# Modulation blocks 16 to 39 computed as rows with column-tiled matmuls, then turned back into columns

A Trainium2 kernel in raw Bass, reviewed for correctness before it was run.

## The reference

~~~python
import jax, jax.numpy as jnp
from jax import lax
import numpy as np
D_MODEL = 1024
BATCH = 1
SEQ = 128
DEPTH = 1
DEC_BATCH = 1
DEC_SEQ = 512
PAST_LEN = 128
GRID_W = 64
D_RNN = 1024
RNN_HEADS = 16
RNN_HB = D_RNN // RNN_HEADS
CONV_W = 4
RG_C = 8.0
D_POOL = 512
POOL_WINDOWS = (2, 4, 8, 16)
POOL_GROUPS = 4
POOL_GW = D_POOL // POOL_GROUPS
D_IN = 2 * D_RNN + D_POOL + 2 * D_MODEL
PEER_HEADS = 8
PEER_DKEY = 256
PEER_DHALF = PEER_DKEY // 2
N_KEYS = 128
N_EXPERTS = N_KEYS * N_KEYS
PEER_TOPK = 16
PEER_BLOCK = 128
EPS = 1e-6
POS_BASE = 10000.0
kernel_name = 'hybrid_rglru_pool_peer_flow_step'
def rmsnorm(x, g):
    xf = x.astype(jnp.float32)
    y = xf * lax.rsqrt(jnp.mean(xf * xf, axis=-1, keepdims=True) + EPS)
    return (y * g.astype(jnp.float32)).astype(x.dtype)
def grid_pos_embed(n_tokens, dtype):
    rows = n_tokens // GRID_W
    nq = D_MODEL // 4
    omega = 1.0 / (POS_BASE ** (jnp.arange(nq, dtype=jnp.float32) / nq))
    r = jnp.broadcast_to(jnp.arange(rows, dtype=jnp.float32)[:, None], (rows, GRID_W)).reshape(-1)
    col = jnp.broadcast_to(jnp.arange(GRID_W, dtype=jnp.float32)[None, :], (rows, GRID_W)).reshape(-1)
    er = r[:, None] * omega[None, :]
    ec = col[:, None] * omega[None, :]
    return jnp.concatenate([jnp.sin(er), jnp.cos(er), jnp.sin(ec), jnp.cos(ec)], axis=-1).astype(dtype)
def dwconv_centred(x, w, b):
    L = x.shape[1]
    xp = jnp.pad(x, ((0, 0), (CONV_W // 2, CONV_W - 1 - CONV_W // 2), (0, 0)))
    out = b
    for k in range(CONV_W):
        out = out + xp[:, k:k + L] * w[k]
    return out
def blockdiag(x, w, b):
    xh = x.reshape(x.shape[0], x.shape[1], RNN_HEADS, RNN_HB)
    return jnp.einsum('blhi,hij->blhj', xh, w).reshape(x.shape) + b
def linear_scan(a, b, h0):
    b = b.at[:, 0].add(a[:, 0] * h0)
    def combine(e1, e2):
        a1, b1 = e1
        a2, b2 = e2
        return a1 * a2, a2 * b1 + b2
    _, h = lax.associative_scan(combine, (a, b), axis=1)
    return h
def rglru_dir(x, wa, ba, wx, bx, lam, h0, reverse):
    xf = x.astype(jnp.float32)
    r = jax.nn.sigmoid(blockdiag(xf, wa.astype(jnp.float32), ba.astype(jnp.float32)))
    i = jax.nn.sigmoid(blockdiag(xf, wx.astype(jnp.float32), bx.astype(jnp.float32)))
    log_a = RG_C * r * jax.nn.log_sigmoid(lam.astype(jnp.float32))
    a = jnp.exp(log_a)
    bterm = jnp.sqrt(-jnp.expm1(2.0 * log_a)) * (i * xf)
    h0f = h0.astype(jnp.float32)
    if reverse:
        h = jnp.flip(linear_scan(jnp.flip(a, 1), jnp.flip(bterm, 1), h0f), 1)
        h_last = h[:, 0]
    else:
        h = linear_scan(a, bterm, h0f)
        h_last = h[:, -1]
    return h.astype(x.dtype), h_last.astype(x.dtype)
def pool_mix(x, pool_w, pool_b, pool_scale):
    B, L, _ = x.shape
    xf = x.astype(jnp.float32)
    cs = jnp.concatenate([jnp.zeros((B, 1, D_POOL), jnp.float32), jnp.cumsum(xf, axis=1)], axis=1)
    t = jnp.arange(L)
    outs = []
    for gi, w in enumerate(POOL_WINDOWS):
        lo = jnp.clip(t - w // 2, 0, L)
        hi = jnp.clip(t + w // 2, 0, L)
        csg = cs[..., gi * POOL_GW:(gi + 1) * POOL_GW]
        cnt = (hi - lo).astype(jnp.float32)[None, :, None]
        outs.append((csg[:, hi] - csg[:, lo]) / cnt)
    pooled = (jnp.concatenate(outs, axis=-1) - xf).astype(x.dtype)
    pg = pooled.reshape(B, L, POOL_GROUPS, POOL_GW)
    y = jnp.einsum('blgi,gij->blgj', pg, pool_w).reshape(B, L, D_POOL) + pool_b
    return y * pool_scale
def mixer(h, w_in, conv_w, conv_b, rg_wa, rg_ba, rg_wx, rg_bx, rg_lambda,
          w_up_rnn, pool_w, pool_b, pool_scale, w_up_pool, w_o, h0f, h0b):
    proj = h @ w_in
    s1, s2, s3, s4 = D_RNN, 2 * D_RNN, 2 * D_RNN + D_POOL, 2 * D_RNN + D_POOL + D_MODEL
    xr, yr, xp, ga, gb = proj[..., :s1], proj[..., s1:s2], proj[..., s2:s3], proj[..., s3:s4], proj[..., s4:]
    xr = dwconv_centred(xr, conv_w, conv_b)
    hf, sf = rglru_dir(xr, rg_wa[0], rg_ba[0], rg_wx[0], rg_bx[0], rg_lambda[0], h0f, False)
    hb, sb = rglru_dir(xr, rg_wa[1], rg_ba[1], rg_wx[1], rg_bx[1], rg_lambda[1], h0b, True)
    branch_a = ((hf + hb) * jax.nn.gelu(yr)) @ w_up_rnn
    branch_b = pool_mix(xp, pool_w, pool_b, pool_scale) @ w_up_pool
    merged = jax.nn.sigmoid(ga) * branch_a + jax.nn.sigmoid(gb) * branch_b
    return merged @ w_o, jnp.stack([sf, sb], axis=1)
def peer(h, wq, keys, u_tab, v_tab):
    B, L, D = h.shape
    T = B * L
    xt = h.reshape(T, D)
    q = (xt @ wq).reshape(T, PEER_HEADS, 2, PEER_DHALF)
    s = jnp.einsum('thpd,hpnd->thpn', q, keys).astype(jnp.float32)
    v1, i1 = lax.top_k(s[:, :, 0], PEER_TOPK)
    v2, i2 = lax.top_k(s[:, :, 1], PEER_TOPK)
    cand = (v1[..., :, None] + v2[..., None, :]).reshape(T, PEER_HEADS, PEER_TOPK * PEER_TOPK)
    sc, ci = lax.top_k(cand, PEER_TOPK)
    e = (jnp.take_along_axis(i1, ci // PEER_TOPK, axis=-1) * N_KEYS
         + jnp.take_along_axis(i2, ci % PEER_TOPK, axis=-1))
    g = jax.nn.softmax(sc, axis=-1).astype(h.dtype)
    nb = T // PEER_BLOCK
    hk = PEER_HEADS * PEER_TOPK
    def block(args):
        xb, eb, gbk = args
        ub = jnp.take(u_tab, eb, axis=0)
        act = jax.nn.gelu(jnp.einsum('cd,ced->ce', xb, ub))
        vb = jnp.take(v_tab, eb, axis=0)
        return jnp.einsum('ce,ced->cd', gbk * act, vb)
    out = lax.map(block, (xt.reshape(nb, PEER_BLOCK, D), e.reshape(nb, PEER_BLOCK, hk),
                          g.reshape(nb, PEER_BLOCK, hk)))
    return out.reshape(B, L, D)
def trunk_layer(x, mod, h0f, h0b, norm1_g, norm2_g, w_in, conv_w, conv_b, rg_wa, rg_ba, rg_wx, rg_bx,
                rg_lambda, w_up_rnn, pool_w, pool_b, pool_scale, w_up_pool, w_o,
                peer_wq, peer_keys, peer_u, peer_v):
    sh1, sc1, g1, sh2, sc2, g2 = jnp.split(mod.astype(x.dtype), 6, axis=-1)
    h = rmsnorm(x, norm1_g) * (1 + sc1) + sh1
    m, st = mixer(h, w_in, conv_w, conv_b, rg_wa, rg_ba, rg_wx, rg_bx, rg_lambda,
                  w_up_rnn, pool_w, pool_b, pool_scale, w_up_pool, w_o, h0f, h0b)
    x = x + g1 * m
    h = rmsnorm(x, norm2_g) * (1 + sc2) + sh2
    x = x + g2 * peer(h, peer_wq, peer_keys, peer_u, peer_v)
    return x, st
def setup_inputs(seed: int = 0) -> dict:
    key = jax.random.key(seed)
    ks = jax.random.split(key, 32)
    f32 = jnp.float32
    def nrm(k, shape, scale):
        return jax.random.normal(k, shape, f32) * scale
    a8 = jax.random.uniform(ks[14], (DEPTH, 2, D_RNN), f32, 0.9, 0.999)
    sig = a8 ** (1.0 / RG_C)
    rg_lambda = jnp.log(sig) - jnp.log1p(-sig)
    return {
        'x_prompt': nrm(ks[0], (BATCH, SEQ, D_MODEL), 1.0),
        'x_sample': nrm(ks[1], (DEC_BATCH, DEC_SEQ, D_MODEL), 1.0),
        'state_rglru': nrm(ks[2], (DEC_BATCH, DEPTH, 2, D_RNN), 0.5),
        'c': nrm(ks[3], (DEC_BATCH, D_MODEL), 1.0),
        'c_ctx': nrm(ks[4], (D_MODEL,), 1.0),
        'norm1_g': 1.0 + nrm(ks[5], (DEPTH, D_MODEL), 0.02),
        'norm2_g': 1.0 + nrm(ks[6], (DEPTH, D_MODEL), 0.02),
        'w_mod': nrm(ks[7], (DEPTH, D_MODEL, 6 * D_MODEL), D_MODEL ** -0.5),
        'b_mod': nrm(ks[8], (DEPTH, 6 * D_MODEL), 0.01),
        'w_in': nrm(ks[9], (DEPTH, D_MODEL, D_IN), D_MODEL ** -0.5),
        'conv_w': nrm(ks[10], (DEPTH, CONV_W, D_RNN), CONV_W ** -0.5),
        'conv_b': nrm(ks[11], (DEPTH, D_RNN), 0.01),
        'rg_wa': nrm(ks[12], (DEPTH, 2, RNN_HEADS, RNN_HB, RNN_HB), RNN_HB ** -0.5),
        'rg_ba': nrm(ks[13], (DEPTH, 2, D_RNN), 0.01),
        'rg_wx': nrm(ks[15], (DEPTH, 2, RNN_HEADS, RNN_HB, RNN_HB), RNN_HB ** -0.5),
        'rg_bx': nrm(ks[16], (DEPTH, 2, D_RNN), 0.01),
        'rg_lambda': rg_lambda,
        'w_up_rnn': nrm(ks[17], (DEPTH, D_RNN, D_MODEL), D_RNN ** -0.5),
        'pool_w': nrm(ks[18], (DEPTH, POOL_GROUPS, POOL_GW, POOL_GW), POOL_GW ** -0.5),
        'pool_b': nrm(ks[19], (DEPTH, D_POOL), 0.01),
        'pool_scale': 1.0 + nrm(ks[20], (DEPTH, D_POOL), 0.02),
        'w_up_pool': nrm(ks[21], (DEPTH, D_POOL, D_MODEL), D_POOL ** -0.5),
        'w_o': nrm(ks[22], (DEPTH, D_MODEL, D_MODEL), D_MODEL ** -0.5),
        'peer_wq': nrm(ks[23], (DEPTH, D_MODEL, PEER_HEADS * PEER_DKEY), D_MODEL ** -0.5),
        'peer_keys': nrm(ks[24], (DEPTH, PEER_HEADS, 2, N_KEYS, PEER_DHALF), PEER_DHALF ** -0.5),
        'peer_u': nrm(ks[25], (DEPTH, N_EXPERTS, D_MODEL), D_MODEL ** -0.5),
        'peer_v': nrm(ks[26], (DEPTH, N_EXPERTS, D_MODEL), 1.0),
        'final_g': 1.0 + nrm(ks[27], (D_MODEL,), 0.02),
    }
def reference(x_prompt, x_sample, state_rglru, c, c_ctx, norm1_g, norm2_g, w_mod, b_mod, w_in,
              conv_w, conv_b, rg_wa, rg_ba, rg_wx, rg_bx, rg_lambda, w_up_rnn, pool_w, pool_b,
              pool_scale, w_up_pool, w_o, peer_wq, peer_keys, peer_u, peer_v, final_g):
    xc = x_prompt
    xs = x_sample + grid_pos_embed(x_sample.shape[1], x_sample.dtype)[None]
    new_states = []
    for l in range(DEPTH):
        mod_ctx = (jax.nn.silu(c_ctx) @ w_mod[l] + b_mod[l])[None, None, :]
        mod_lat = (jax.nn.silu(c) @ w_mod[l] + b_mod[l])[:, None, :]
        h0 = jnp.zeros((xc.shape[0], D_RNN), xc.dtype)
        xc, st = trunk_layer(xc, mod_ctx, h0, h0, norm1_g[l], norm2_g[l], w_in[l], conv_w[l], conv_b[l],
                             rg_wa[l], rg_ba[l], rg_wx[l], rg_bx[l], rg_lambda[l], w_up_rnn[l], pool_w[l],
                             pool_b[l], pool_scale[l], w_up_pool[l], w_o[l], peer_wq[l], peer_keys[l],
                             peer_u[l], peer_v[l])
        new_states.append(st)
        xs, _ = trunk_layer(xs, mod_lat, state_rglru[:, l, 0], state_rglru[:, l, 1], norm1_g[l], norm2_g[l],
                            w_in[l], conv_w[l], conv_b[l], rg_wa[l], rg_ba[l], rg_wx[l], rg_bx[l],
                            rg_lambda[l], w_up_rnn[l], pool_w[l], pool_b[l], pool_scale[l], w_up_pool[l],
                            w_o[l], peer_wq[l], peer_keys[l], peer_u[l], peer_v[l])
    y_prompt = rmsnorm(xc, final_g)
    y_sample = rmsnorm(xs, final_g)
    new_state_rglru = jnp.stack(new_states, axis=1)
    return (y_prompt, y_sample, new_state_rglru)
_drawn_inputs = setup_inputs
def setup_inputs(seed=0):
    import zlib
    import numpy as np
    out = dict(_drawn_inputs(seed))
    spreads = {}
    factors = {'rg_ba': 32.162,
     'rg_bx': 16.334,
     'pool_b': 4.361,
     'pool_scale': 3.482,
     'final_g': 29.426,
     'conv_b': 2.73}
    for name, (base, spread) in spreads.items():
        noise = np.random.default_rng([zlib.crc32(name.encode()), seed]).standard_normal(out[name].shape)
        drawn = base * np.exp(spread * noise) if base else spread * noise
        out[name] = __import__('jax').numpy.asarray(drawn.astype(out[name].dtype))
    for name, factor in factors.items():
        out[name] = (out[name] * factor).astype(out[name].dtype)
    return out
~~~

## The kernel before

This version passed the check below.

Parts that the change does not touch are left out, as marked.

~~~python
import concourse.bass as bass
from concourse import mybir
D = 1024
KC = D // 128
TA, TB = 128, 512
T = TA + TB
HALF = T // 2
NT = T // 128
HEADS, TOPK, NKEY = 8, 16, 128
SLOTS = HEADS * TOPK
EPS = 1e-6
RAW, SPL, SBANKS = 4, 2, 2
GAP = 3
W = TA + GAP + TB + 1
WH = W // 2
PADX = 16
PW = PADX + TA + PADX + TB + PADX
BIG = -3.0e38
UR, VR = 8, 4
KS = 32
TD = TB - KS
C0 = TA + KS
U1, U2 = 68, 60
NG = SLOTS + KS * SLOTS // 128
D1 = 88
KEPT = 48
PAIRS = 112
V_N1, V_N2, V_BMOD, V_CW, V_CB, V_BA, V_BX, V_LAM, V_PB, V_PS, V_FG, V_ST, V_END = (
    0, 8, 16, 64, 96, 104, 120, 136, 152, 156, 160, 168, 184)
NB = 112
NE = 128
B_U, B_V = NB, NB + NE
# ... lines 33 to 42 left out
def beside(m):
# ... lines 44 to 47 left out
    return [("yr", 7), ("gb", 7)] if m == 6 else [("upp", 6), ("upp", 7)]
def after(name, m):
    if name == "ga":
        return [14 + m] if m >= 2 else []
    if name == "upr":
        return [22 + m]
    if name == "wo":
        return [30 + 2 * m, 31 + 2 * m] if m < 2 else [32 + m]
    return []
def stream():
    out = [("mod", m) for m in range(RAW)]
    for name, m in products():
        out.append((name, m))
        out += [("mod", n) for n in after(name, m)]
        if (name, m) == ("wq", 1):
            out += [("mod", 40 + n) for n in range(8)]
    return out
G = {p: n for n, p in enumerate(products())}
POS = {p: n for n, p in enumerate(stream())}
def dram_block(name, m):
    if name == "mod":
        return m if m < 16 else 36 + 8 * ((m - 16) // 4) + 2 * ((m - 16) % 4) + 1
    base, step = {"xp": (16, 1), "xr": (20, 1), "yr": (28, 1), "ga": (36, 8), "upr": (38, 8), "gb": (40, 8),
                  "upp": (42, 8), "wo": (100, 1), "wq": (108, 1)}[name]
    return base + step * m
P_U = len(G)
P_V = P_U + NE
N_PAIR = P_U // 2
MODC = 416
def MODB(m):
    return 0 if 30 <= m < 40 else 1
S_H1, S_PB, S_A, S_MG, S_H2, S_END = 0, 8, 12, 20, 28, 36
def hold(eng, sem, value, settled):
    eng.wait_ge(sem, value)
    eng.sem_inc(settled, 1)
class Chain:
    def __init__(self, eng, sem, settled):
        self.eng, self.sem, self.settled, self.total, self.base, self.n, self.looping = eng, sem, settled, 0, 0, 0, False
# ... lines 86 to 89 left out
    def leave(self, times):
        assert self.n == self.per, (self.n, self.per)
        self.total += times * self.per
        self.base, self.n, self.looping = self.total, 0, False
    def link(self, ins):
        ins.then_inc(self.sem, 1)
        self.n += 1
    def wait(self):
        if isinstance(self.base, int):
            self.eng.wait_ge(self.sem, self.base + self.n)
        else:
            hold(self.eng, self.sem, self.base + self.n, self.settled)
    def step(self, ins):
        self.link(ins)
        self.wait()
def build(nc, xT, posT, cT, vecs_d, iota_d, invc_d, gw_d, pw_d, keys_d, wblk, ublk, u_tab, v_tab, ident_d, iota128_d, gel_d, gate_d, yT, st_out):
    f32, f32r, u32, bf16 = mybir.dt.float32, mybir.dt.float32r, mybir.dt.uint32, mybir.dt.bfloat16
    ALU, ACT, AX = mybir.AluOpType, mybir.ActivationFunctionType, mybir.AxisListType
    ds = bass.ds
    keep = []
    def sb(name, shape, dt=f32):
        g = nc.sbuf_tensor(name, shape, dt)
# ... lines 112 to 117 left out
    def sem(name):
        return nc.semaphore(name).__enter__()
# ... lines 120 to 204 left out
    CI = sb("CI", [128, 3, SLOTS], u32)
# ... lines 206 to 210 left out
    SC = sb("SC", [128, NT * SLOTS])
# ... lines 212 to 216 left out
    E = sb("E", [128, NG], u32)
# ... lines 218 to 224 left out
    ohB = sb("ohB", [128, 2, 4, 128])
    ohA = sb("ohA", [128, 2, 4, 128])
    acc, acc2 = htok, htok2
    P = [nc.psum_tensor(f"P{b}", [128, 2, 512], f32).__enter__() for b in range(4)]
    gate_flat = gate_d.rearrange("(c q) a b -> c (q a b)", c=8)
    gate_in = gate_flat.rearrange("c (p m) -> c p m", p=128)
    gate_out = gate_flat.rearrange("c (p n t) -> c p n t", p=128, n=NKEY)
    x_park = gate_flat[7].rearrange("(p m) -> p m", p=128)[:, 0:KC * T].rearrange("p (k t) -> p k t", k=KC)
    def row(n):
        return rows[:, n, :] if n < VR else rowsX[:, n - VR, :]
    rrow = P[2][:, :, :].rearrange("p a n -> p (a n)")[:, 0:T]
    last_tiles = ((0, 0), (KS, 128 - KS), (C0, 0), (C0 + 128, 0), (384, KS), (512, 0))
    names = ("x_ld x_pk x_up c_ld pos_ld small_ld keys_ld x_sv x_re tb_ready x_ready ones_ready csig_ready c_ready sq_done sq_used ms_ready std_ready norm_t "
             "hF_ready hi_ready lo_ready prod_done xpp_ready pooled_ready poolmm_done py_ready sp_e sp_ready "
             "conv_done gates_done sig_done gates_act dir_done a_ready merged_ready score_done S_ready "
             "head_done scm_ready exp_ready tr_done htok_ready e_ready row_free act_ready gel_ready acc_ready "
             "accT_done x3_ready y_ready y_st st_st st_ready dve_c act_c mod_ready pool_held dve_held "
             "w_hi act_held eg_ready gel_free bank_free gmm_done oh_ready sm_ready tr2_done wf_ready "
             "whi_ready wlo_ready same_ready sum_done hi_first rinv_ready rrow_done val_done ctx_ready accS_done pairs_ready ctx_sum crow_mm crow_ready crow_tr mod_read").split()
    gel_st = [sem(f"gel_st{j}") for j in range(2)]
    gate_st = [sem(f"gate_st{j}") for j in range(2)]
    gs_ld = [sem(f"gs_ld{j}") for j in range(4)]
    gt_ld = [sem(f"gt_ld{j}") for j in range(2)]
    s = {n: sem(n) for n in names}
    raw_ld = [sem(f"raw_ld{j}") for j in range(RAW)]
    raw_used = [sem(f"raw_used{j}") for j in range(RAW)]
    psum_free = [sem(f"psum_free{j}") for j in range(4)]
    mod_ld = [sem(f"mod_ld{j}") for j in range(6)]
    row_ld = [sem(f"row_ld{j}") for j in range(UR)]
    block = nc.Block().__enter__()
    crow = gygb[0:2, :, :].rearrange("p k t -> p (k t)")[:, 0:16 * 128]
    def col(j):
        return vecs[:, j:j + 1]
    def vcol(j, n=1):
        return vecs[:, ds(j, n)]
    NSMALL = 5
    def used(eng, name, m):
        pos = POS[name, m]
        eng.wait_ge(raw_used[pos % RAW], pos // RAW)
    def evicted(eng, name, m):
        g = G[name, m]
# ... lines 266 to 278 left out
    def _(sp_):
        sp_.dma_start(cvec[:, :], cT).then_inc(s["c_ld"], 16)
        sp_.dma_start(vecs[:, :], vecs_d).then_inc(s["c_ld"], 16)
        sp_.dma_start(ident[:, :], ident_d).then_inc(s["c_ld"], 16)
        for n, (name, m) in enumerate(stream()):
            if n == RAW:
                for b in range(12):
                    if b == 4:
                        sp_.dma_start(x[:, :, :], xT).then_inc(s["x_ld"], 16)
                        sp_.dma_start(tb[:, :, 0:TB], posT).then_inc(s["pos_ld"], 16)
                    sp_.dma_start(modraw[:, b, :], wblk[dram_block("mod", RAW + b), :, :]).then_inc(mod_ld[b // 2], 16)
            if n == 6:
                for dst, src in ((invc[:, :, :], invc_d), (poolw[:, :, :], pw_d), (gw[:, :, :], gw_d),
# ... lines 292 to 304 left out
            if RAW <= n < 2 * RAW:
                sp_.wait_ge(s["crow_mm"], (n - RAW) // 2 + 1)
            elif n >= RAW:
                sp_.wait_ge(raw_used[j], n // RAW - 1)
            kk = 512 if name == "upp" else D
            sp_.dma_start(raw[:, j, 0:kk], wblk[dram_block(name, m), :, 0:kk]).then_inc(raw_ld[j], 16)
        with sp_.Fori(0, NE // RAW) as i:
            for j in range(RAW):
                sp_.wait_ge(raw_used[j], i + B_U // RAW - 1)
                sp_.dma_start(raw[:, j, :], ublk[ds(i * RAW + j, 1), :, :].rearrange("a p n -> (a p) n")
                              ).then_inc(raw_ld[j], 16)
        def value_block(i, j):
            sp_.wait_ge(raw_used[j], i + B_V // RAW - 1)
            sp_.dma_start(raw[:, j, :], v_tab[ds(i * (RAW * 128) + j * 128, 128), :]).then_inc(raw_ld[j], 16)
        def gate_block(i, j):
            sp_.dma_start(gsr[:, j, :], gel_d[ds(i * 4 + j, 1), :, 0:TD].rearrange("a p n -> (a p) n")
# ... lines 321 to 364 left out
    def _(pool):
        def high_of(name, m):
            g, n = G[name, m], POS[name, m]
            pool.wait_ge(raw_ld[n % RAW], n // RAW * 16 + 16)
            pool.tensor_copy(wHi[:, g % 2, :], raw[:, n % RAW, :]).then_inc(s["hi_first"], 1)
        def low_of(name, m):
            g, r, kk = G[name, m], POS[name, m] % RAW, 512 if name == "upp" else D
            if g < 2:
                pool.wait_ge(s["hi_first"], g + 1)
            else:
                pool.wait_ge(s["w_hi"], g + 1)
            pool.tensor_tensor(wLo[:, g % 2, 0:kk], raw[:, r, 0:kk], wHi[:, g % 2, 0:kk].bitcast(f32),
                               ALU.subtract).then_inc(raw_used[r], 1)
        def low(i, per, n):
            pool.wait_ge(s["w_hi"], i * per + (P_U + n + 1))
            pool.tensor_tensor(wLo[:, n % 2, :], raw[:, n % 4, :], wHi[:, n % 2, :].bitcast(f32),
                               ALU.subtract).then_inc(raw_used[n % 4], 1)
        for name, m in products():
            if G[name, m] < 2:
                high_of(name, m)
            low_of(name, m)
        def indices(i, per, col, buf, at, n, count, last=True):
            pool.tensor_copy(Eg[:, buf, at:at + n], E[:, ds(col, n)]).then_inc(s["eg_ready"], 1)
            if last:
# ... lines 389 to 420 left out
        for k in (0, 2):
            pool.wait_ge(s["sq_done"], 2 * KC + k + 2)
            pool.tensor_tensor(hs[:, k, C0:T], hs[:, k, C0:T], hs[:, k + 1, C0:T], ALU.add).then_inc(s["pairs_ready"], 1)
    @block.tensor
    def _(pe):
        def cols(t2, k, h):
            return t2[:, k, h * HALF:(h + 1) * HALF]
        def product(name, m, hi, lo, kk=KC, settled=None):
# ... lines 429 to 432 left out
            for k in range(kk):
# ... lines 434 to 436 left out
                for a, (w_, xs) in enumerate(((wHi, (hi, lo)), (wLo, (hi,)))):
                    for b, x_ in enumerate(xs):
                        for h in range(2):
                            last = nc.tensor.matmul(P[g % 2][:, h, 0:HALF], w_[:, g % 2, k * 128:(k + 1) * 128],
                                                    cols(x_, k, h), start=(st and a == 0 and b == 0),
                                                    stop=(k == kk - 1 and a == 1))
            last.then_inc(s["prod_done"], 1)
        def norm_sum(n):
            pe.wait_ge(s["sq_used"], (n + 1) * KC)
            for h in range(2):
                last = nc.tensor.matmul(P[2][:, h, 0:HALF], ones[:, :], rstd[:, h * HALF:(h + 1) * HALF],
                                        start=True, stop=True)
            last.then_inc(s["sum_done"], 1)
        def modulation(m):
            n = POS["mod", m]
            pe.wait_ge(raw_ld[n % RAW], n // RAW * 16 + 16)
            for k in range(KC):
                last = nc.tensor.matmul(P[3][:, MODB(m), MODC + m * 2:MODC + m * 2 + 2], raw[:, n % RAW, k * 128:(k + 1) * 128],
                                        cvec[:, 2 * k:2 * k + 2], start=(k == 0), stop=(k == KC - 1))
            last.then_inc(raw_used[n % RAW], 1)
        def pool_matmul(m):
            pe.wait_ge(s["pooled_ready"], m + 1)
            if m > 0:
                pe.wait_ge(s["py_ready"], m)
            for h in range(2):
                last = nc.tensor.matmul(P[2][:, h, 0:HALF], poolw[:, m, :], pooled[:, h * HALF:(h + 1) * HALF],
                                        start=True, stop=True)
            last.then_inc(s["poolmm_done"], 1)
        def modulation_rows(r):
            if r < 2:
                src = raw[:, 2 * r:2 * r + 2, :]
                for j in range(2 * r, 2 * r + 2):
                    pe.wait_ge(raw_ld[j], 16)
            else:
                src = modraw[:, 2 * r - 4:2 * r - 2, :]
                pe.wait_ge(mod_ld[r - 2], 32)
            for k in range(KC):
                last = nc.tensor.matmul(P[r // 4][0:2, r // 2 % 2, r % 2 * 256:r % 2 * 256 + 256]
                                        .rearrange("p (a n) -> p a n", a=2), cvec[:, 2 * k:2 * k + 2],
                                        src[:, :, k * 128:(k + 1) * 128], start=(k == 0), stop=(k == KC - 1))
            last.then_inc(s["crow_mm"], 1)
        pe.wait_ge(s["ones_ready"], 1)
        pe.wait_ge(s["c_ready"], 1)
        for r in range(6):
            modulation_rows(r)
# ... lines 482 to 484 left out
        for half in range(2):
            pe.wait_ge(s["crow_ready"], half + 1)
            for m in range(8 * half, 8 * half + 8):
                last = nc.tensor.transpose(P[3][:, 1, MODC + m * 2:MODC + m * 2 + 2], crow[:, m * 128:(m + 1) * 128],
                                           ident[0:2, 0:2])
        last.then_inc(s["crow_tr"], 1)
        product("xp", 0, hHi, hLo, settled=S_H1)
        product("yr", 0, hHi, hLo)
# ... lines 493 to 505 left out
        def gates(m, d):
            if d == 0:
                pe.wait_ge(s["conv_done"], m + 1)
            if m or d:
                pe.wait_ge(s["sig_done"], 2 * m + d)
            for kind in range(2):
                for h in range(2):
                    last = nc.tensor.matmul(P[2 + kind][:, h, 0:WH], gw[:, (d * 2 + kind) * 8 + m, :],
                                            xc[:, m % 2, h * WH:(h + 1) * WH], start=True, stop=True)
            last.then_inc(s["gates_done"], 1)
        for m in range(KC):
            gates(m, 0)
            for n, (name, b) in enumerate(beside(m)):
                if n == 1:
                    gates(m, 1)
                if name == "upp":
                    product(name, b, pbHi, pbLo, 4)
                else:
                    product(name, b, hHi, hLo)
        def modulations(name, m):
            for n in after(name, m):
                modulation(n)
        for m in range(2, 6):
            product("ga", m, hHi, hLo)
            if m == 2:
                pe.wait_ge(s["sig_done"], 2 * KC)
            modulations("ga", m)
        pe.wait_ge(s["lo_ready"], S_MG)
        for m in range(KC):
            product("upr", m, aHi, aLo)
            modulations("upr", m)
            if m + 6 < KC:
                product("ga", m + 6, hHi, hLo)
                modulations("ga", m + 6)
        for m in range(KC):
            product("wo", m, hHi, hLo, settled=S_MG if m == 0 else None)
            modulations("wo", m)
        norm_sum(1)
        pe.wait_ge(s["mod_read"], 1)
        for m in range(40, 48):
            modulation(m)
        pe.wait_ge(s["keys_ld"], 16)
        def scores(i, j):
            evicted(pe, "wq", i * 4 + j)
            if i * 4 + j < 2:
                pe.wait_ge(s["htok_ready"], j + 1)
            pr = 2 + j % 2
            if i * 4 + j >= 2:
                pe.wait_ge(s["S_ready"], i * 4 + j - 1)
            for t in range(NT):
                last = nc.tensor.matmul(P[pr][:, t // 4, (t % 4) * 128:(t % 4 + 1) * 128],
                                        qf[j % 2][:, t * 128:(t + 1) * 128],
                                        keysT[:, ds(i * 4 + j, 1), :].rearrange("p a n -> p (a n)"),
                                        start=True, stop=True)
            last.then_inc(s["score_done"], 1)
        def token_rows(n):
            if n:
                pe.wait_ge(s["mod_read"], 2)
            for k in range(KC):
                c0, c1 = ((0, TA), (TA, C0))[n]
# ... lines 566 to 578 left out
        def expert_scores(i, n0, j):
            pe.wait_ge(raw_used[j], i + (B_U + n0) // 4)
            pe.wait_ge(s["gel_free"], i * 4 + (n0 + j + 1))
            for k in range(KC):
# ... lines 583 to 616 left out
        def context_sums():
# ... lines 618 to 622 left out
            last.then_inc(s["accT_done"], 1)
            pe.wait_ge(s["same_ready"], 1)
            pe.wait_ge(s["x3_ready"], 3)
            for k in range(KC):
                last = nc.tensor.matmul(P[1][:, 0, k * KS:(k + 1) * KS], acc2[:, k * 128:(k + 1) * 128], same[:, :],
                                        start=True, stop=True)
            last.then_inc(s["accS_done"], 1)
        def last_norm():
            def sums(tile, src, first=False, final=False):
# ... lines 632 to 635 left out
            for k in (0, 2, 4, 5, 6, 7):
                if k < 4:
                    pe.wait_ge(s["pairs_ready"], k // 2 + 1)
                else:
                    pe.wait_ge(s["sq_done"], 2 * KC + (k if k < 6 else k + 1) + 1)
                for tile in range(2, 6):
                    sums(tile, hs[:, k, :], first=(k == 0 and tile == 2))
            pe.wait_ge(s["ctx_sum"], 1)
            for tile in range(2):
                last = sums(tile, sq[:, 0, :], final=(tile == 1))
            last.then_inc(s["sum_done"], 1)
            pe.wait_ge(s["rinv_ready"], 1)
            for tile, (c0, skip) in enumerate(last_tiles):
                last = nc.tensor.matmul(rrow[:, c0 + skip:c0 + 128], rinv[:, tile, 0:1].broadcast_to([128, 128]),
                                        ident[:, skip:128], start=True, stop=True)
            last.then_inc(s["rrow_done"], 1)
        def values(i, j, first=False, final=False):
            pe.wait_ge(raw_used[j], i + B_V // 4)
            pe.wait_ge(s["wlo_ready"], i * 4 + (j + 1))
            for k in ((4, 5, 6, 7, 2, 3, 0, 1) if first else range(KC)):
                if first and k == 2:
# ... lines 657 to 664 left out
                if final:
                    last.then_inc(s["val_done"], 1)
                if final and k == 5:
                    context_sums()
            if not final:
                last.then_inc(s["prod_done"], 1)
        for j in range(4):
            values(0, j, first=(j == 0))
        with pe.Fori(1, NE // 4 - 1) as i:
            for j in range(4):
                values(i, j)
        for j in range(4):
            values(NE // 4 - 1, j, final=(j == 3))
        last_norm()
    @block.scalar
    def _(act):
        def actf(out, in_, f, **kw):
            return nc.scalar.activation(out, in_, f, **kw)
        def squares(n):
            for k in range(KC):
                c = n * KC + k
                if n == 1:
                    split(G["wo", k] + 2)
                    evicted(act, "wo", k)
                if c >= 2:
                    act.wait_ge(s["sq_used"], c - 1)
                actf(sq[:, k % 2, :], (x2 if n == 2 else x)[:, k, :], ACT.Square).then_inc(s["sq_done"], 1)
        def split(g):
            name, m = products()[g]
            n, kk = POS[name, m], 512 if name == "upp" else D
            act.wait_ge(raw_ld[n % RAW], n // RAW * 16 + 16)
            if g >= 2:
                act.wait_ge(s["prod_done"], g - 1)
            actf(wHi[:, g % 2, 0:kk], raw[:, n % RAW, 0:kk], ACT.Copy).then_inc(s["w_hi"], 1)
        def w_hi(p, j, use, sl):
            act.wait_ge(raw_ld[j], use * 16 + 16)
            act.wait_ge(s["prod_done"], p - 1)
            actf(wHi[:, sl, :], raw[:, j, :], ACT.Copy).then_inc(s["w_hi"], 1)
        def his(n0, n, dst, src, ready, r0):
            with act.Fori(0, n) as k:
                act.wait_ge(ready, k + (r0 + 1))
                actf(dst[:, ds(k, 1), :], src[:, ds(k, 1), :], ACT.Copy).then_inc(s["hi_ready"], 1)
        def normed(n, scl, sh0):
            act.wait_ge(s["ms_ready"], n + 1)
            actf(rstd[:, :], rstd[:, :], ACT.Sqrt).then_inc(s["std_ready"], 1)
            act.wait_ge(s["mod_ready"], n + 1)
            with act.Fori(0, KC) as k:
# ... lines 712 to 718 left out
                act.wait_ge(s["hF_ready"], k + (n * KC + 1))
                actf(hHi[:, ds(k, 1), :], hs[:, ds(k, 1), :], ACT.Copy).then_inc(s["hi_ready"], 1)
        act.sem_inc(s["w_hi"], 2)
        act.sem_inc(s["gel_free"], 2)
        act.sem_inc(s["bank_free"], 2)
        act.wait_ge(s["c_ld"], 48)
        actf(csig[:, :], cvec[:, :], ACT.Sigmoid).then_inc(s["csig_ready"], 1)
        act.wait_ge(s["sp_e"], 1)
        actf(spt[:, 0, :], spt[:, 0, :], ACT.Exp).then_inc(s["act_c"], 1)
# ... lines 728 to 743 left out
        def pooled_out(m):
# ... lines 745 to 751 left out
            act.wait_ge(s["py_ready"], m + 1)
            actf(pbHi[:, m, :], pyf[:, :], ACT.Copy).then_inc(s["hi_ready"], 1)
        def xr_out(m):
            g = G["xr", m]
# ... lines 756 to 777 left out
        def upp_out(m):
            g = G["upp", m]
            split(g + 2)
            multiplied(act, "upp", m)
            actf(halves(tb[:, m, :]), P[g % 2][:, :, 0:HALF], ACT.Copy).then_inc(psum_free[g % 2], 1)
        def ga_out(m):
            g = G["ga", m]
# ... lines 785 to 811 left out
        xr_out(0)
        xr_out(1)
        for m in range(KC):
            sigs(m, 0)
            around = beside(m)
            out_of(*around[0])
            sigs(m, 1)
            act.wait_ge(s["act_c"], 1 + 4 * m + 2)
            for d in range(2):
                actf(gr[d][:, :, :], gr[d][:, :, :], ACT.Tanh, scale=sp4[:, d * 8 + m:d * 8 + m + 1]
                     ).then_inc(s["act_c"], 1)
            act.wait_ge(s["act_c"], 1 + 4 * m + 4)
            for d in range(2):
                actf(gs[d][:, :, :], gr[d][:, :, :], ACT.Sqrt).then_inc(s["gates_act"], 1)
            for name, b in around[1:]:
                out_of(name, b)
        for m in range(2, 6):
            ga_out(m)
            if m == 2:
                act.wait_ge(s["a_ready"], KC)
                for k in range(KC):
                    actf(aHi[:, k, :], hs[:, k, :], ACT.Copy).then_inc(s["hi_ready"], 1)
        def merged_hi(k):
            act.wait_ge(s["merged_ready"], k + 1)
            actf(hHi[:, k, :], hs[:, k, :], ACT.Copy).then_inc(s["hi_ready"], 1)
        for m in range(KC):
            split(G["upr", m] + 2)
            if m + 6 < KC:
                ga_out(m + 6)
            if m >= 2:
                multiplied(act, "ga", KC - 1)
                merged_hi(m - 2)
        merged_hi(KC - 2)
        merged_hi(KC - 1)
        squares(1)
        normed(1, scl2, 24)
        def q_out(j):
            if j < 14:
                split(G["wq", j] + 2)
            else:
                w_hi(G["wq", j] + 2, j % 2, B_U // RAW, j % 2)
            multiplied(act, "wq", j)
            if j >= 2:
                act.wait_ge(s["score_done"], j - 1)
            actf(qf[j % 2][:, :].rearrange("p (h n) -> p h n", h=2), P[j % 2][:, :, 0:HALF], ACT.Copy
                 ).then_inc(psum_free[j % 2], 1)
        def s_out(j):
            act.wait_ge(s["score_done"], j + 1)
            pr = 2 + j % 2
            S_ = score_of(j)
            actf(S_[:, 0:512], P[pr][:, 0, :], ACT.Copy)
            actf(S_[:, 512:640], P[pr][:, 1, 0:128], ACT.Copy).then_inc(s["S_ready"], 1)
        def token_rows(n):
            act.wait_ge(s["tr_done"], n + 1)
# ... lines 866 to 899 left out
        def value_halves(i, j):
# ... lines 901 to 903 left out
            act.wait_ge(s["prod_done"], i * 4 + (P_V + j - 1))
            actf(wfHi[j % 2][:, :], wf[j % 2][:, :], ACT.Copy).then_inc(s["whi_ready"], 1)
        def gate_block(ib, j, half, off):
            last = isinstance(ib, int) and ib * 4 + j == U2 - 1
            if not last:
                gelu_out(ib, U1, j)
            for q in range(2):
                act.wait_ge(s["gmm_done"], ib * 8 + (j * 2 + q + 1))
                dst = stage[:, half, :, ds(off + q * 4, 4)].rearrange("p n t -> p t n")
                actf(dst, P[1][:, q, :].rearrange("p (t n) -> p t n", t=4), ACT.Copy).then_inc(s["bank_free"], 1)
            if last:
                value_halves(0, 0)
# ... lines 916 to 943 left out
        for k in range(KC):
            if k == 6:
                act.wait_ge(s["ctx_ready"], 1)
                actf(hs[:, :, 0:C0], x2[:, :, 0:C0], ACT.Square).then_inc(s["sq_done"], 1)
            act.wait_ge(s["x3_ready"], k + 1)
            actf(hs[:, k, C0:T], x2[:, k, C0:T], ACT.Square).then_inc(s["sq_done"], 1)
        act.wait_ge(s["ms_ready"], 3)
        actf(rinv[:, :, :], rinv[:, :, :], ACT.Sqrt).then_inc(s["std_ready"], 1)
    @block.vector
    def _(dve):
        V = nc.vector
        ch = Chain(dve, s["dve_c"], s["dve_held"])
        def los(n0, n, dst, hi, src):
            with dve.Fori(0, n) as k:
                dve.wait_ge(s["hi_ready"], k + (n0 + 1))
                V.tensor_tensor(dst[:, ds(k, 1), :], src[:, ds(k, 1), :], hi[:, ds(k, 1), :].bitcast(f32),
                                ALU.subtract).then_inc(s["lo_ready"], 1)
        def mods(m0, cnt):
            if m0:
                used(dve, "mod", m0 + cnt - 1)
            else:
                dve.wait_ge(s["crow_tr"], 1)
            for g in range(2):
                ch.link(V.tensor_tensor(mod[:, m0:m0 + cnt, g], P[3][:, MODB(m0), MODC + 2 * m0 + g:MODC + 2 * (m0 + cnt):2],
                                        vecs[:, V_BMOD + m0:V_BMOD + m0 + cnt], ALU.add))
            ch.wait()
        def scale(dst, m_sc, vg, ready):
            for g in range(2):
                last = V.scalar_tensor_tensor(out=dst[:, :, g], in0=mod[:, m_sc:m_sc + KC, g], scalar=1.0,
                                              in1=vecs[:, vg:vg + KC], op0=ALU.add, op1=ALU.mult)
            last.then_inc(ready, 1)
        def square_sum(n, k):
            c = n * KC + k
            dve.wait_ge(s["sq_done"], c + 1)
            if k == 0:
                V.tensor_copy(rstd[:, :], sq[:, k % 2, :]).then_inc(s["sq_used"], 1)
            else:
                dve.wait_ge(s["sq_used"], c)
                V.tensor_tensor(rstd[:, :], rstd[:, :], sq[:, k % 2, :], ALU.add).then_inc(s["sq_used"], 1)
        def inv_rms(n):
            dve.wait_ge(s["sum_done"], n + 1)
            V.tensor_scalar(rstd[:, :].rearrange("p (h n) -> p h n", h=2), P[2][:, :, 0:HALF], 1.0 / D, EPS,
                            ALU.mult, ALU.add).then_inc(s["ms_ready"], 1)
            dve.wait_ge(s["std_ready"], n + 1)
            ch.step(V.reciprocal(rstd[:, :], rstd[:, :]))
        def normed(n):
            with dve.Fori(0, KC) as k:
                V.tensor_tensor(hs[:, ds(k, 1), :].rearrange("p a n -> p (a n)"),
                                x[:, ds(k, 1), :].rearrange("p a n -> p (a n)"), rstd[:, :], ALU.mult
                                ).then_inc(s["norm_t"], 1)
        V.memset(ones[:, :], 1.0).then_inc(s["ones_ready"], 1)
        ch.link(V.memset(spt[:, 2, :], 0.0))
        dve.wait_ge(s["csig_ready"], 1)
        V.tensor_tensor(cvec[:, :], cvec[:, :], csig[:, :], ALU.mult).then_inc(s["c_ready"], 1)
        dve.wait_ge(s["x_ld"], 16)
        dve.wait_ge(s["pos_ld"], 16)
        V.tensor_tensor(x[:, :, TA:T], x[:, :, TA:T], tb[:, :, 0:TB], ALU.add).then_inc(s["x_ready"], 1)
        dve.wait_ge(s["c_ld"], 48)
        lam = vecs[:, V_LAM:V_LAM + 16]
        ch.step(V.tensor_scalar(spt[:, 0, :], lam, -1.0, None, ALU.mult))
        ch.step(V.tensor_tensor(sp[:, :], spt[:, 0, :], lam, ALU.min))
        V.tensor_copy(spt[:, 0, :], sp[:, :]).then_inc(s["sp_e"], 1)
        dve.wait_ge(s["act_c"], 1)
        e_, z_, z2 = spt[:, 0, :], spt[:, 1, :], spt[:, 3, :]
        ch.step(V.tensor_scalar(z_, e_, 2.0, None, ALU.add))
        ch.step(V.reciprocal(z_, z_))
        ch.step(V.tensor_tensor(z_, z_, e_, ALU.mult))
        ch.step(V.tensor_tensor(z2, z_, z_, ALU.mult))
        ch.step(V.tensor_scalar(e_, z2, 1.0 / 17.0, 1.0 / 15.0, ALU.mult, ALU.add))
        for n in (13, 11, 9, 7, 5, 3, 1):
            ch.step(V.tensor_tensor(e_, e_, z2, ALU.mult))
            ch.step(V.tensor_scalar(e_, e_, 1.0 / n, None, ALU.add))
        ch.step(V.tensor_tensor(e_, e_, z_, ALU.mult))
# ... lines 1017 to 1019 left out
        V.tensor_reduce(same[:, :], ident[:, :].rearrange("p (s t) -> p t s", t=KS), AX.X, ALU.add
                        ).then_inc(s["same_ready"], 1)
        V.tensor_tensor(pbias[:, :], vecs[:, V_PB:V_PB + 4], vecs[:, V_PS:V_PS + 4], ALU.mult)
        V.memset(px[:, :], 0.0).then_inc(s["xpp_ready"], 1)
# ... lines 1024 to 1026 left out
        for half in range(2):
            dve.wait_ge(s["crow_mm"], 4 * half + 4)
            V.tensor_copy(crow[:, half * 1024:(half + 1) * 1024].rearrange("p (b n) -> p b n", b=2), P[half][0:2, :, :]
                          ).then_inc(s["crow_ready"], 1)
        mods(0, 16)
        scale(scl1, 8, V_N1, s["mod_ready"])
# ... lines 1033 to 1039 left out
        for m in range(4):
# ... lines 1041 to 1056 left out
            for (c0, c1, o) in ((0, TA, PADX), (TA, T, 2 * PADX)):
                ch.link(V.tensor_tensor(pooled[:, c0:c1], src[:, c0 + o:c1 + o], invc[:, m, c0:c1], ALU.mult))
            ch.wait()
            for (c0, c1, o) in ((0, TA, PADX), (TA, T, 2 * PADX)):
                last = V.tensor_tensor(pooled[:, c0:c1], pooled[:, c0:c1], px[:, c0 + o:c1 + o], ALU.subtract)
# ... lines 1062 to 1309 left out
        def low(i, per, prod, n):
            dve.wait_ge(s["w_hi"], i * per + (prod + n + 1))
            V.tensor_tensor(wLo[:, n % 2, :], raw[:, n % 4, :], wHi[:, n % 2, :].bitcast(f32), ALU.subtract
                            ).then_inc(raw_used[n % 4], 1)
        def one_hots(i, first, vecs, final=False):
            for b in range(12):
# ... lines 1316 to 1361 left out
        def expert_weights(i, final=False):
            for j in range(16):
# ... lines 1364 to 1380 left out
                low(i, 16, P_V, j)
                dve.wait_ge(s["whi_ready"], i * 16 + (j + 1))
                V.tensor_tensor(wfLo[j % 2][:, :], wf[j % 2][:, :], wfHi[j % 2][:, :].bitcast(f32), ALU.subtract
                                ).then_inc(s["wlo_ready"], 1)
                if isinstance(i, int) and i == 0 and j == 0:
                    start_sums()
# ... lines 1387 to 1395 left out
        def latent_out(k):
            dve.wait_ge(s["val_done"], k + 1)
            V.scalar_tensor_tensor(out=x2[:, k, C0:T], in0=P[k // 2][:, k % 2, 0:TD], scalar=mod[:, 40 + k, 1:2],
                                   in1=x2[:, k, C0:T], op0=ALU.mult, op1=ALU.add).then_inc(s["x3_ready"], 1)
# ... lines 1400 to 1402 left out
        for k in range(KC):
            V.scalar_tensor_tensor(out=x2[:, k, 0:TA], in0=P[0][:, k // 4, (k % 4) * 128:(k % 4 + 1) * 128],
                                   scalar=mod[:, 40 + k, 0:1], in1=x2[:, k, 0:TA], op0=ALU.mult, op1=ALU.add)
        dve.wait_ge(s["accS_done"], 1)
        for k in range(KC):
            last = V.scalar_tensor_tensor(out=x2[:, k, TA:C0], in0=P[1][:, 0, k * KS:(k + 1) * KS],
                                          scalar=mod[:, 40 + k, 1:2], in1=x2[:, k, TA:C0], op0=ALU.mult, op1=ALU.add)
        last.then_inc(s["ctx_ready"], 1)
        for k in range(6, KC):
            latent_out(k)
        dve.wait_ge(s["sq_done"], 2 * KC + 7)
        V.tensor_reduce(sq[:, 0, 0:C0], hs[:, :, 0:C0].rearrange("p k c -> p c k"), AX.X, ALU.add).then_inc(s["ctx_sum"], 1)
        dve.wait_ge(s["sum_done"], 3)
        V.tensor_scalar(rinv[:, :, :].rearrange("p t a -> p (t a)"), P[1][:, 1, 0:12], 1.0 / D, EPS,
                        ALU.mult, ALU.add).then_inc(s["ms_ready"], 1)
        dve.wait_ge(s["std_ready"], 3)
        V.reciprocal(rinv[:, :, :], rinv[:, :, :]).then_inc(s["rinv_ready"], 1)
        dve.wait_ge(s["rrow_done"], 1)
        for k in range(KC):
            V.scalar_tensor_tensor(out=hs[:, k, :], in0=x2[:, k, :], scalar=vecs[:, V_FG + k:V_FG + k + 1], in1=rrow,
                                   op0=ALU.mult, op1=ALU.mult).then_inc(s["y_ready"], 1)
    block.__exit__(None, None, None)
def layout(inputs):
# ... lines 1426 to 1430 left out
    def blocks(w, order=None):
        K, M = w.shape
# ... lines 1433 to 1439 left out
    cc = np.tile(np.arange(gridw, dtype=np.float32), TB // gridw)
# ... lines 1441 to 1477 left out
def kernel(**inputs):
# ... lines 1479 to 1484 left out
    args = [nc.dram_tensor("in_" + n, a.shape, f32, kind="ExternalInput").ap() for n, a in arrays.items()]
    args.append(nc.dram_tensor("gel_scratch", (NE, 128, TB), f32, kind="Internal").ap())
    args.append(nc.dram_tensor("gate_scratch", (NE, 128, TB), f32, kind="Internal").ap())
    args.append(nc.dram_tensor("yT", (128, KC, T), f32, kind="ExternalOutput").ap())
    args.append(nc.dram_tensor("st", (128, 2, KC), f32, kind="ExternalOutput").ap())
# ... lines 1490 to 1495 left out
~~~

## The change

Modulation blocks 16 to 39 should cost the tensor engine less than eight full weight loads for a two-column product. The change makes the conditioning vector the stationary operand, zero-padded to 32 columns in `c32`. Each weight block streams through four column tiles into the four quadrants of a bank of `P[2]`. ScalarE copies that bank to `mrow`, and one small matmul against `same[:, 0:2]` sums the four partial rows and turns them into the old columns of `P[3]`. Each turn is deferred to the next `modulations` call so that the copy overlaps a product, and the last one is flushed after `norm_sum(1)`.

~~~diff
--- before.py
+++ after.py
@@ -63,8 +63,9 @@
             out += [("mod", 40 + n) for n in range(8)]
     return out
 G = {p: n for n, p in enumerate(products())}
 POS = {p: n for n, p in enumerate(stream())}
+TURN = {m: n for n, m in enumerate(m for name, m in stream() if name == "mod" and 16 <= m < 40)}
 def dram_block(name, m):
     if name == "mod":
         return m if m < 16 else 36 + 8 * ((m - 16) // 4) + 2 * ((m - 16) % 4) + 1
     base, step = {"xp": (16, 1), "xr": (20, 1), "yr": (28, 1), "ga": (36, 8), "upr": (38, 8), "gb": (40, 8),
@@ -239,9 +240,9 @@
              "conv_done gates_done sig_done gates_act dir_done a_ready merged_ready score_done S_ready "
              "head_done scm_ready exp_ready tr_done htok_ready e_ready row_free act_ready gel_ready acc_ready "
              "accT_done x3_ready y_ready y_st st_st st_ready dve_c act_c mod_ready pool_held dve_held "
              "w_hi act_held eg_ready gel_free bank_free gmm_done oh_ready sm_ready tr2_done wf_ready "
-             "whi_ready wlo_ready same_ready sum_done hi_first rinv_ready rrow_done val_done ctx_ready accS_done pairs_ready ctx_sum crow_mm crow_ready crow_tr mod_read").split()
+             "whi_ready wlo_ready same_ready sum_done hi_first c32_ready mrow_ready mod_tr rinv_ready rrow_done val_done ctx_ready accS_done pairs_ready ctx_sum crow_mm crow_ready crow_tr mod_read").split()
     gel_st = [sem(f"gel_st{j}") for j in range(2)]
     gate_st = [sem(f"gate_st{j}") for j in range(2)]
     gs_ld = [sem(f"gs_ld{j}") for j in range(4)]
     gt_ld = [sem(f"gt_ld{j}") for j in range(2)]
@@ -453,8 +454,26 @@
             for k in range(KC):
                 last = nc.tensor.matmul(P[3][:, MODB(m), MODC + m * 2:MODC + m * 2 + 2], raw[:, n % RAW, k * 128:(k + 1) * 128],
                                         cvec[:, 2 * k:2 * k + 2], start=(k == 0), stop=(k == KC - 1))
             last.then_inc(raw_used[n % RAW], 1)
+        def modulation_parts(m):
+            n, b = POS["mod", m], TURN[m]
+            pe.wait_ge(s["c32_ready"], 1)
+            pe.wait_ge(raw_ld[n % RAW], n // RAW * 16 + 16)
+            if b >= 2:
+                pe.wait_ge(s["mrow_ready"], b - 1)
+            for a in range(0, KC, 4):
+                for j in range(4):
+                    k = a + j
+                    last = nc.tensor.matmul(P[2][32 * j:32 * j + 32, b % 2, 0:128], c32[:, k, :],
+                                            raw[:, n % RAW, k * 128:(k + 1) * 128], start=(a == 0), stop=(a > 0),
+                                            tile_position=(0, 32 * j))
+            last.then_inc(raw_used[n % RAW], 1)
+        def modulation_turn(m):
+            pe.wait_ge(s["same_ready"], 1)
+            pe.wait_ge(s["mrow_ready"], TURN[m] + 1)
+            nc.tensor.matmul(P[3][:, MODB(m), MODC + m * 2:MODC + m * 2 + 2], mrow[:, TURN[m] % 2, :], same[:, 0:2],
+                             start=True, stop=True).then_inc(s["mod_tr"], 1)
         def pool_matmul(m):
             pe.wait_ge(s["pooled_ready"], m + 1)
             if m > 0:
                 pe.wait_ge(s["py_ready"], m)
@@ -521,11 +540,18 @@
                 if name == "upp":
                     product(name, b, pbHi, pbLo, 4)
                 else:
                     product(name, b, hHi, hLo)
+        unturned = []
         def modulations(name, m):
+            while unturned:
+                modulation_turn(unturned.pop(0))
             for n in after(name, m):
-                modulation(n)
+                if n < 40:
+                    modulation_parts(n)
+                    unturned.append(n)
+                else:
+                    modulation(n)
         for m in range(2, 6):
             product("ga", m, hHi, hLo)
             if m == 2:
                 pe.wait_ge(s["sig_done"], 2 * KC)
@@ -539,9 +565,11 @@
                 modulations("ga", m + 6)
         for m in range(KC):
             product("wo", m, hHi, hLo, settled=S_MG if m == 0 else None)
             modulations("wo", m)
+        pe.wait_ge(s["mrow_ready"], len(TURN))
         norm_sum(1)
+        modulations("wo", KC)
         pe.wait_ge(s["mod_read"], 1)
         for m in range(40, 48):
             modulation(m)
         pe.wait_ge(s["keys_ld"], 16)
@@ -679,13 +707,20 @@
     @block.scalar
     def _(act):
         def actf(out, in_, f, **kw):
             return nc.scalar.activation(out, in_, f, **kw)
+        def mod_rows(name, m):
+            for n in after(name, m):
+                used(act, "mod", n)
+                if TURN[n] >= 2:
+                    act.wait_ge(s["mod_tr"], TURN[n] - 1)
+                actf(mrow[:, TURN[n] % 2, :], P[2][:, TURN[n] % 2, 0:128], ACT.Copy).then_inc(s["mrow_ready"], 1)
         def squares(n):
             for k in range(KC):
                 c = n * KC + k
                 if n == 1:
                     split(G["wo", k] + 2)
+                    mod_rows("wo", k)
                     evicted(act, "wo", k)
                 if c >= 2:
                     act.wait_ge(s["sq_used"], c - 1)
                 actf(sq[:, k % 2, :], (x2 if n == 2 else x)[:, k, :], ACT.Square).then_inc(s["sq_done"], 1)
@@ -826,8 +861,9 @@
             for name, b in around[1:]:
                 out_of(name, b)
         for m in range(2, 6):
             ga_out(m)
+            mod_rows("ga", m)
             if m == 2:
                 act.wait_ge(s["a_ready"], KC)
                 for k in range(KC):
                     actf(aHi[:, k, :], hs[:, k, :], ACT.Copy).then_inc(s["hi_ready"], 1)
@@ -835,10 +871,12 @@
             act.wait_ge(s["merged_ready"], k + 1)
             actf(hHi[:, k, :], hs[:, k, :], ACT.Copy).then_inc(s["hi_ready"], 1)
         for m in range(KC):
             split(G["upr", m] + 2)
+            mod_rows("upr", m)
             if m + 6 < KC:
                 ga_out(m + 6)
+                mod_rows("ga", m + 6)
             if m >= 2:
                 multiplied(act, "ga", KC - 1)
                 merged_hi(m - 2)
         merged_hi(KC - 2)
@@ -958,9 +996,11 @@
                 dve.wait_ge(s["hi_ready"], k + (n0 + 1))
                 V.tensor_tensor(dst[:, ds(k, 1), :], src[:, ds(k, 1), :], hi[:, ds(k, 1), :].bitcast(f32),
                                 ALU.subtract).then_inc(s["lo_ready"], 1)
         def mods(m0, cnt):
-            if m0:
+            if m0 in (16, 30):
+                dve.wait_ge(s["mod_tr"], m0 + cnt - 16)
+            elif m0:
                 used(dve, "mod", m0 + cnt - 1)
             else:
                 dve.wait_ge(s["crow_tr"], 1)
             for g in range(2):
@@ -994,8 +1034,12 @@
         V.memset(ones[:, :], 1.0).then_inc(s["ones_ready"], 1)
         ch.link(V.memset(spt[:, 2, :], 0.0))
         dve.wait_ge(s["csig_ready"], 1)
         V.tensor_tensor(cvec[:, :], cvec[:, :], csig[:, :], ALU.mult).then_inc(s["c_ready"], 1)
+        ch.link(V.memset(c32[:, :, :], 0.0))
+        dve.wait_ge(s["c_ready"], 1)
+        ch.wait()
+        V.tensor_copy(c32[:, :, 0:2], cvec[:, :].rearrange("p (k g) -> p k g", g=2)).then_inc(s["c32_ready"], 1)
         dve.wait_ge(s["x_ld"], 16)
         dve.wait_ge(s["pos_ld"], 16)
         V.tensor_tensor(x[:, :, TA:T], x[:, :, TA:T], tb[:, :, 0:TB], ALU.add).then_inc(s["x_ready"], 1)
         dve.wait_ge(s["c_ld"], 48)
~~~

## The check

The check is the build for the chip, then a run in the instruction-level simulator with its race detector on. The run must end, and the outputs must be finite and agree with the reference within bounds. The ways it can end:

A. it passes
B. a data race: two accesses to the same memory (SBUF, PSUM or DRAM) that nothing orders, a PSUM bank conflict among them
C. a semaphore race: a wait that different increments can meet, or an increment or clear that is not ordered with a wait and can change what the wait sees
D. deadlock or hang: instructions wait on each other for ever, whether the build finds the cycle, the simulator stops, or the run times out
E. NaN or inf turns up in an output or on the way
F. wrong values: finite, but they differ from the reference by more than the check allows
G. a read of memory that was never written or still holds another tile's data, or an access out of bounds
H. the build refuses the kernel: no space, an operand or instruction that the hardware rules do not allow, or a check of the builder such as low-precision accumulation
I. the chip stops the program with an error

## The review, before the run

**Arithmetic.** Tile j sums k = j and k = j+4 into partitions 32j to 32j+31. `same[p, t]` is 1 where p % 32 == t, so `mrow.T @ same[:, 0:2]` adds rows 32j+g over j, which is the full sum. The padded columns of `c32` write zeros, so ScalarE reads no unwritten PSUM. The four open groups lie in different quadrants of the bank, so their start flags do not disturb each other (the Trainium skill, "PSUM — Partial Sum Buffer").

**Order of `TURN`.** The stream gives 16, 17, 18, 19, 22, 20, 23, 21, 24..29, 30..39. Turns 0 to 13 are exactly blocks 16 to 29, so `mod_tr >= 14` and `mod_tr >= 24` are the right counts.

**`P[2]` banks.** The first write follows `sig_done` 16. Block b waits for `mrow_ready >= b - 1`, so the copy of b-2 is done. `norm_sum(1)` waits for all 24 copies. Safe.

**`mrow` slots.** ScalarE waits for `mod_tr >= TURN - 1`, so turn b-2 has read the slot. Safe.

**`c32`.** The memset is covered by `ch.wait()`, the copy follows `c_ready`, and PE waits for `c32_ready`. Safe.

**Cycles.** For `wo` 0, blocks 30 and 31 need turns 12 and 13. Turn 12 comes at `upr` 7, and turn 13 comes first in `modulations("wo", 0)`. The visible ScalarE and PE orders do not lock. The DVE places of `mods(16, 14)` and `mods(30, 10)` are hidden. The first must follow the low halves that `wo` 0 needs, and the second must follow the last `square_sum(1, k)`.

**Declarations.** `c32` and `mrow` are not declared in the diff. They must already stand in the omitted lines, or the build stops on an undefined name.

**Least trusted: the flush, `modulations("wo", KC)`.** It is meant only to empty `unturned`, but the function then runs `for n in after(name, m)`. For `wo`, `after` returns `[32 + m]` for any m >= 2 and has no upper limit. With KC = 8 it returns `[40]`. Since 40 is not below 40, the `else` branch issues `modulation(40)`. A few lines later `for m in range(40, 48): modulation(m)` issues it again.

Writing `P[3]` twice would be harmless. The second `last.then_inc(raw_used[n % RAW], 1)` is not.

Let p be `POS["mod", 40]`, r = p % 4 and v = p // 4. The first call brings `raw_used[r]` to v. SP loads block 44, at position p+4, into the same slot after `sp_.wait_ge(raw_used[j], n // RAW - 1)`, which is v. That wait is met by the first call, while the second call still has eight matmuls that read `raw[:, r, :]`. Nothing orders those reads against the DMA write. The `mod_read` wait between the two calls is no help, because it constrains PE and not SP.

SP is probably already parked there. Slots r+1 to r+3 were last held by block 39, `wq` 0 and `wq` 1, whose reads finish around the last `wo` products.

The surplus persists. The second call leaves `raw_used[r]` at v+1, which is the value the `wq` 2 load waits for. That load can therefore overwrite block 44 before `modulation(44)` has read it. Two loads can then also be in flight on one `raw_ld[r]`. Every later use of slot r, the U and V loops included, is released one use early.

The race detector should report the raw slot first: PE reading block 40 a second time against the DMA of block 44. Wrong values or a semaphore complaint on `raw_ld` or `raw_used` would follow from the same surplus count.

Chances: A 3%, B 61%, C 9%, D 8%, E 1%, F 4%, G 1%, H 12%, I 1%.

Forecast: B

## The result

The version failed with a data race.

~~~text
RaceCondition: Single-core race (core 0)
WRITE(raw) without proper synchronization with prior op READ(raw) which is PE instruction #3069, but this WRITE is only synchronized with PE instructions through #3068. The current op is SDMA packets on HWDGE queue of SP (qSPDynamicHW) engines 0,1,2,3,4,5,6,7,8,9,10,11,12,13,14,15 (#118 on engine 0).
Prior Instruction I-5277 :  PE Matmult wait:S[raw_ld2]>=368 out=[dt.float32@P3_set+1008:[[1024, 128], [1, 2]]] in=[dt.float32@cvec_set:[[16, 128], [1, 2]], dt.float32@raw_set+2048:[[4096, 128], [1, 128]]] start_tensor_calc=True stop_tensor_calc=False tile_size=(128, 128) tile_position=(0, 0) 
Current Instruction I-264 :  SP DMACopy wait:S[raw_used2]>=22 out=[dt.float32@raw_set+2048:[[4096, 128], [1, 1024]]] in=[dt.float32@in_wblk_set+12189696:[[1024, 128], [1, 1024]]] queue=qSPDynamicHW mode=Copy oob_is_err=True cce_op=AluOpType.bypass single_packet=False ant_dge_precooked=True  update:S[raw_ld2]+=16
~~~

## The repair

A later version passed the same check. Against the failing version:

~~~diff
--- before.py
+++ after.py
@@ -536,21 +536,23 @@
             gates(m, 0)
             for n, (name, b) in enumerate(beside(m)):
                 if n == 1:
                     gates(m, 1)
                 if name == "upp":
                     product(name, b, pbHi, pbLo, 4)
                 else:
                     product(name, b, hHi, hLo)
         unturned = []
-        def modulations(name, m):
+        def turn_parts():
             while unturned:
                 modulation_turn(unturned.pop(0))
+        def modulations(name, m):
+            turn_parts()
             for n in after(name, m):
                 if n < 40:
                     modulation_parts(n)
                     unturned.append(n)
                 else:
                     modulation(n)
         for m in range(2, 6):
             product("ga", m, hHi, hLo)
             if m == 2:
@@ -562,19 +564,19 @@
             modulations("upr", m)
             if m + 6 < KC:
                 product("ga", m + 6, hHi, hLo)
                 modulations("ga", m + 6)
         for m in range(KC):
             product("wo", m, hHi, hLo, settled=S_MG if m == 0 else None)
             modulations("wo", m)
         pe.wait_ge(s["mrow_ready"], len(TURN))
         norm_sum(1)
-        modulations("wo", KC)
+        turn_parts()
         pe.wait_ge(s["mod_read"], 1)
         for m in range(40, 48):
             modulation(m)
         pe.wait_ge(s["keys_ld"], 16)
         def scores(i, j):
             evicted(pe, "wq", i * 4 + j)
             if i * 4 + j < 2:
                 pe.wait_ge(s["htok_ready"], j + 1)
             pr = 2 + j % 2
~~~

## Which parts matter

Each of these was run through the same check:

- only the part of the repair at lines 545 to 548 (from `def modulations(name, m):`) of the failing version: failed with a data race, as before

## Why

**The fault.** The new flush line on PE, `modulations("wo", KC)`, was needed only for its first half, `while unturned: modulation_turn(unturned.pop(0))`. The same function then runs `for n in after(name, m)`. For `wo` with m = 8, `after` reaches `[32 + m]`, which has no upper limit, and returns `[40]`. Because 40 is not below 40, the `else` branch runs `modulation(40)`. The loop `for m in range(40, 48): modulation(m)` runs it again a few lines later. Block 40 is loaded once, so it should be released once, after its last read.

**How the message comes about.** The prior instruction writes `P3_set+1008`. Bank 1 starts at 512 and `MODC + 80` is 496, so this is m = 40. It reads `raw_set+2048`, which is slot 2, at its first 128 columns, so it is the k = 0 matmul. Its wait, `raw_ld2` at 368, is 23 × 16, which gives `n // RAW` = 22 and position 90.

The DMA fills slot 2 and waits for `raw_used2` at 22. By `n // RAW - 1` its position is 94, which is block 44. Its source offset agrees: 12189696 / 131072 = 93, and `dram_block("mod", 44)` is 36 + 56 + 1 = 93.

With one release per use, `raw_used2` reaches 22 when the last matmul of `modulation(40)` completes. Here the first call delivers that 22, so the DMA may start. The second call has still to read the slot, and nothing orders its reads against the write.

"Only synchronized with PE instructions through #3068" fits this. #3068 would be the eighth matmul of the first call, which carries the increment, and #3069 the first matmul of the second call. The two calls print alike, so this rests on the numbering and on where the increment stands.

**The repair.** It moves the draining loop into `turn_parts()` and calls that in place of `modulations("wo", KC)`. The replaced call line is the cure. Block 40 is again read once, `raw_used[2]` again rises once per use, and the last turn is still issued, so `mod_tr` can reach 24.

The split around `def modulations(name, m):` only provides the name. Run alone, it failed with a data race, as before; in that form the old call still reaches `after`. The new call line alone would have no function to call; that form was not run. This is a real cure, since the surplus reads and the surplus increment are gone, and no wait was loosened or hidden. No line of the printed repair is unrelated to it.

**Not settled.** The first `modulation(40)` also wrote `P[3]` bank 1 before `pe.wait_ge(s["mod_read"], 1)`. The increment of `mod_read` is in lines left out, so it is not shown whether that was a second fault. The surplus would also satisfy the `wq` 2 load, which waits for 23, before `modulation(44)` has read its block. The run stopped earlier, so that effect was not seen.

## On a chip

Yes, it could do harm: the DMA of block 44 can land in slot 2 while PE reads block 40 again, which could spoil the two columns of block 40, and the surplus release lets the `wq` 2 load overwrite block 44 too early. This rests on the code and on the Trainium skill, "Trainium Architecture — The Big Picture", which says that engines run independently and that unsynchronised access to the same memory is a real hazard. No chip run is shown, so whether the timing would hit is open.

## The review in hindsight

The review was right in letter, cause and both parties. It predicted "PE reading block 40 a second time against the DMA of block 44", and the tool reported a PE read of that slot for block 40 against that DMA; that it is the second read is inferred from the numbering and the increment, as under Why.

The deciding step was to evaluate the helper at its new argument: "For `wo`, `after` returns `[32 + m]` for any m >= 2 and has no upper limit. With KC = 8 it returns `[40]`." It then followed the first call's `then_inc` on `raw_used` to the load that waits for that value, and it saw that `mod_read` holds PE and not SP.

There is one real gap. "Writing `P[3]` twice would be harmless" does not consider that the first of the two writes comes before `pe.wait_ge(s["mod_read"], 1)`, the wait placed in front of the original loop. The order of the two lines in the diff shows that the early call escapes this guard. Whether that mattered cannot be read from the printed code.

## What to carry to other kernels

When a helper that both drains pending work and issues new work is called once more only to drain, evaluate its issuing half at the new argument. Index arithmetic such as `[32 + m]` without an upper limit can name a block that another loop already handles.

For a ring of buffers guarded by a counting semaphore, check that each load is released exactly as often as the refill's wait counts, here once. If two consumers of one load each release it, the first release can free the slot before the second has finished reading, and a wait that sits on the consumer's engine after that first release does not hold back the engine that refills the slot.
